# A change to a kernel

A Trainium2 kernel in raw Bass. Each change is traced through the code before it is run; then its result is given, and at the end why.

## The inputs

From the reference program:

~~~python
D_MODEL = 1024
BATCH = 1
SEQ = 256
DEPTH = 2
CTX_LEN = 256
GRID_W = 64
EPS = 1e-6
BR_WIDTH = D_MODEL // 2
N_BRANCH = 3
DA_SUB = 64
DA_VDIM = 2 * DA_SUB
DA_HEADS = BR_WIDTH // DA_VDIM
DA_QK = DA_HEADS * 2 * DA_SUB
BLOCK_Q = 128
ROPE_BASE = 10000.0
ROPE_NF = DA_SUB // 4
HY_WIDTH = BR_WIDTH
HY_SHORT = 3
HY_BANDS = 16
HY_EMB = 1 + 2 * HY_BANDS
HY_HIDDEN = 64
HY_TARGET = 1e-2
HY_FAST_DECAY = 0.3
HY_SLOW_DECAY = 1.5
HY_MIN_DECAY = math.log(HY_TARGET) / HY_SLOW_DECAY
HY_MAX_DECAY = math.log(HY_TARGET) / HY_FAST_DECAY
GM_WIDTH = BR_WIDTH
GM_GROUPS = 8
GM_CHUNK = 128
COL_K = 0
COL_V = COL_K + DA_QK
COL_Q = COL_V + BR_WIDTH
COL_GA = COL_Q + DA_QK
COL_HY = COL_GA + BR_WIDTH
COL_GB = COL_HY + 3 * HY_WIDTH
COL_GM = COL_GB + BR_WIDTH
COL_GC = COL_GM + 2 * GM_WIDTH
COL_MG = COL_GC + BR_WIDTH
COL_END = COL_MG + N_BRANCH * D_MODEL
DEPTH_2 = 1
HEAD_DIM = 64
ROPE_DIM = HEAD_DIM // 4
ROPE_THETA = 500000.0
NORM_EPS = 1e-6
ATTN_SCALE = HEAD_DIM ** -0.5
def setup_inputs(seed=0):
    out = dict(first_inputs(seed))
    for name, value in second_inputs(seed + 1).items():
        if name != "x":
            out[name + "_2"] = value
    return out
def setup_inputs(seed=0):
    import zlib
    import numpy as np
    out = dict(_drawn_inputs(seed))
    spreads = {}
    factors = {'ada_b': 2.77,
     'da_lambda': 6.628,
     'da_subln': 5.5,
     'hy_short_b': 3.892,
     'gm_ln_g': 8.0,
     'gm_ln_b': 8.0,
     'gm_bs': 3.044,
     'nsa_q_gain_2': 6.534,
     'nsa_kc_gain_2': 8.0,
     'nsa_ks_gain_2': 8.0,
     'nsa_kw_gain_2': 8.0,
     'nsa_pe_k_2': 8.0,
     'nsa_pe_v_2': 3.997,
     'moba_q_gain_2': 6.482,
     'moba_k_gain_2': 7.4,
     'g_ple_2': 3.849}
    for name, (base, spread) in spreads.items():
        noise = np.random.default_rng([zlib.crc32(name.encode()), seed]).standard_normal(out[name].shape)
        drawn = base * np.exp(spread * noise) if base else spread * noise
        out[name] = __import__('jax').numpy.asarray(drawn.astype(out[name].dtype))
    for name, factor in factors.items():
        out[name] = (out[name] * factor).astype(out[name].dtype)
    return out
~~~

## The kernel

This version passes the check below. Parts that the changes do not touch are left out, as marked.

~~~python
import math
import numpy as np
import concourse.bass as bass
from concourse import mybir
F32 = mybir.dt.float32
F32R = mybir.dt.float32r
I32 = mybir.dt.int32
ACT = mybir.ActivationFunctionType
ALU = mybir.AluOpType
AXX = mybir.AxisListType.X
P = 128
D = 1024
# ... lines 13 to 43 left out
CONST_B = [("hy_z", 33, TOK)] + [(f"hy_{n}{l}", r, c) for l in range(DEPTH) for n, r, c in
           (("w1", 33, 64), ("b1", 64, 1), ("w2", 64, 64), ("b2", 64, 1), ("freq", 64, 2), ("sw", P, 48), ("bias", P, 4))] + \
# ... lines 46 to 67 left out
def plan():
# ... lines 69 to 93 left out
    for l in range(DEPTH):
# ... lines 95 to 102 left out
        for m in range(12):
            add("hy", l, m, n, 1)
# ... lines 105 to 177 left out
class Kernel:
# ... lines 179 to 223 left out
        if self.dry:
            return None, 0
        return self.sems[f"raw{t % RAW}"], 16 * (t // RAW + 1)
    def sb(self, name, shape, dt=F32):
        return self.nc.alloc_sbuf_tensor(name, shape, dt)
    def memory(self):
        nc, sb = self.nc, self.sb
        self.G = [nc.alloc_psum_tensor(f"gemm_bank{i}", [P, 512], F32) for i in range(4)]
        self.M = [nc.alloc_psum_tensor(f"misc_bank{i}", [P, 512], F32) for i in range(4)]
        self.raw = sb("raw", [P, RAW, 1024])
        self.whi = sb("whi", [P, SPLIT, 1024], F32R)
        self.wlo = sb("wlo", [P, SPLIT, 1024], F32R)
        self.x = sb("x", [P, KT, ALL])
        at = nc.sbuf_base
        self.hhi = sb("hhi", [P, KT, ALL], F32R)
        self.branch_out = nc.alloc_sbuf_tensor_at("branch_out", [P, KT, ALL], F32, offset=at)
        self.hlo = sb("hlo", [P, KT, ALL], F32R)
        at = nc.sbuf_base
        self.arena = sb("arena", [P, 24, ALL])
        self.arena_r = nc.alloc_sbuf_tensor_at("arena_r", [P, 24, ALL], F32R, offset=at)
        at = nc.sbuf_base
        self.y = sb("y", [P, 12, ALL])
        self.y_r = nc.alloc_sbuf_tensor_at("y_r", [P, 12, ALL], F32R, offset=at)
        self.tmp = sb("tmp", [P, 5, ALL])
        self.shared = sb("shared", [P, 2048])
        self.stat = sb("stat", [P, 40])
        self.sq_sum = sb("sq_sum", [P, ALL])
        self.hy_rs = sb("hy_rs", [P, BT])
        self.cond_w = sb("cond_w", [P, KT, 32])
        self.mods = [sb(f"mod{l}", [P, 24, 2]) for l in range(DEPTH)]
        self.modA = sb("modA", [P, KT, 2])
        self.subg = [sb(f"sub_gain{l}", [P, 1]) for l in range(DEPTH)]
        self.lam_t = self.tmp[:, 2, 0:128].rearrange("p (j d) -> p j d", j=2)
        self.lam_e = [sb(f"lam_e{l}", [P, 4]) for l in range(DEPTH)]
        self.pos = sb("pos", [P, TOK], I32)
        self.cmp_xh = sb("cmp_xh", [P, 16, 2 * NCMP], F32R)
        self.cmp_xl = sb("cmp_xl", [P, 16, 2 * NCMP], F32R)
        self.cmp_hid = sb("cmp_hid", [P, 2, 2 * NCMP])
        self.kc_t = sb("kc_t", [P, 2, 16])
        self.vc_t = sb("vc_t", [16, P])
        self.gate2 = sb("gate2", [P, 2, 24])
        self.const_0 = self.tmp[:, 0, 0:sum(c for _, _, c in CONST_0)]
        self.const_a = sb("const_a", [P, sum(c for _, _, c in CONST_A)])
        self.const_b = sb("const_b", [P, sum(c for _, _, c in CONST_B)])
        self.c = {}
        for whole, parts in ((self.const_0, CONST_0), (self.const_a, CONST_A), (self.const_b, CONST_B)):
            at = 0
            for name, rows, cols in parts:
                self.c[name] = whole[0:rows, at:at + cols]
                at += cols
        self.ident = self.c["ident"]
        self.cond = self.c["cond"].rearrange("p (k s) -> p k s", s=32)
        self.rope = self.c["rope"].rearrange("p (a t) -> p a t", a=2)
        self.rows = self.c["lambda"]
        self.lambdas = self.c["lambda"].rearrange("p (l j d) -> p l j d", l=DEPTH, j=4)
        self.sw = [self.c[f"hy_sw{l}"].rearrange("p (m j) -> p m j", j=4) for l in range(DEPTH)]
        self.head_sum = self.c["head_sum"].rearrange("p (n h) -> p n h", n=14)
        self.cmp_add = self.c["cmp_add"].rearrange("p (i n) -> p i n", i=2)
        self.dft = self.shared[:, 0:512].rearrange("p (a n) -> p a n", a=2)
        self.idft = self.shared[:, 512:1024].rearrange("p (a n) -> p a n", a=4)
        self.odd = self.shared[:, 1024:2048].rearrange("p (a n) -> p a n", a=2)
        a, y = self.arena, self.y
        self.freq = a[:, 20:24, :]
        self.K, self.Q, self.V = a[:, 12:16, :], a[:, 16:20, :], a[:, 20:24, :]
        self.hy_w3 = y[0:64, 4:6, :].rearrange("p a n -> p (a n)")
        self.decay = y[:, 6:8, :]
        self.kre, self.kim = y[:, 8:10, :], y[:, 10:12, :]
        self.wt = y[:, 4:6, :].rearrange("p a (b q) -> p (a b) q", q=TOK)
        self.ln_g, self.ln_b = a[:, 8, :], a[:, 9, :]
        self.gm_ws = a[:, 10:12, :].rearrange("p a (g q) -> p (a g) q", q=P)
        self.gm_bs = a[:, 12, :]
        self.head_spread = self.shared[0:32, 0:1792].rearrange("p (a n) -> p a n", a=14)
        self.ck_w2 = self.shared[:, 1792:1920].rearrange("p (a n) -> p a n", a=2)
        self.cv_w2 = self.shared[:, 1920:2048].rearrange("p (a n) -> p a n", a=2)
        self.ple = y[:, 8, :]
        self.cos, self.sin = self.x[:, 6, TOK:ALL], self.x[:, 7, TOK:ALL]
        self.mask = self.y[:, 9, 0:2 * P]
        self.Z = a[:, 0:8, :].rearrange("p a (b t) -> p (a b) t", t=TOK)
        self.cmp_X = y[:, 10, 0:32 * NCMP].rearrange("p (a n) -> p a n", a=16)
        self.cmp_pair = self.tmp[:, 2, 0:2 * P].rearrange("p (g t) -> p g t", g=2)
        self.cmp_rows, self.cmp_lin = self.tmp[0:2 * NCMP, 3, 0:256], self.tmp[0:2 * NCMP, 3, 256:512]
        self.VM, self.VS = a[:, 8:10, :], a[:, 10:12, :]
        self.bsel = [a[:, 18 + n // 2, (n % 2) * TOK:(n % 2) * TOK + TOK] for n in range(12)] + [y[:, n, TOK:ALL] for n in range(4, 8)]
        self.hr = self.tmp[0:32, 4, 0:TOK]
        self.factor = self.x[:, 3, TOK:TOK + 64].rearrange("p (i j a c) -> p i j a c", i=2, j=4, a=2)
        self.gates = self.x[:, 3, TOK + 64:TOK + 128].rearrange("p (i j a c) -> p i j a c", i=2, j=4, a=2)
        self.YN = y[:, 0:2, :].rearrange("p a (b t) -> p (a b) t", t=TOK)
        self.YM = y[:, 2:4, :].rearrange("p a (b t) -> p (a b) t", t=TOK)
        self.E = [a[:, 12 + ab, :].rearrange("p (b t) -> p b t", t=TOK) for ab in range(2)]
        self.E2 = a[:, 14, :].rearrange("p (b t) -> p b t", t=TOK)
        self.PT = [a[:, 15 + ab, :].rearrange("p (b k q) -> p b k q", b=2, k=2) for ab in range(2)]
        self.PT2 = a[:, 17, :].rearrange("p (b k q) -> p b k q", b=2, k=2)
        self.PTc = y[0:NCMP, 11, 0:2 * P].rearrange("p (b q) -> p b q", b=2)
        self.Ec = y[:, 11, 2 * P:2 * P + 32].rearrange("p (b n) -> p b n", b=2)
        self.diag = [self.x[:, 0:3, TOK + ab * P:TOK + ab * P + P] for ab in range(2)]
        self.astat = [self.stat[:, 12 * ab:12 * ab + 12] for ab in range(2)]
        self.acc2 = a[:, 0:8, TOK:ALL]
        self.ah = self.arena_r[:, 0:11, :].rearrange("p a (b t) -> p (a b) t", t=TOK)
        self.al = self.arena_r[:, 11:22, :].rearrange("p a (b t) -> p (a b) t", t=TOK)
        self.ph, self.pl = self.arena_r[:, 22, :], self.arena_r[:, 23, :]
        self.out_banks = self.G + self.M
        self.mh, self.ml = self.arena_r[:, 0:8, :], self.arena_r[:, 8:16, :]
    def three(self, out, w_hi, w_lo, r_hi, r_lo, first, last):
        mm = self.pe.matmul
        mm(out, w_lo, r_hi, start=first, stop=False)
        mm(out, w_hi, r_lo, start=False, stop=False)
        return mm(out, w_hi, r_hi, start=False, stop=last)
    def pe_bank(self, use):
        if use >= 4:
            self.pe.wait_ge(*self.at("evac", use - 4))
        return self.G[use % 4]
    def pe_part(self, T, part):
        s = T.t % SPLIT
        if part == 0:
            self.pe.wait_ge(*self.at("tile_lo", T.t))
            self.pe_bank(T.use)
        for k in range(PARTS[part], PARTS[part + 1]):
            c = slice(k * P, (k + 1) * P)
            m = self.three(self.G[T.use % 4][:, 0:T.n], self.whi[:, s, c], self.wlo[:, s, c], self.hhi[:, k, 0:T.n], self.hlo[:, k, 0:T.n], k == 0, k == KT - 1)
        if part == 2:
            m.then_inc(*self.mark("tile_used", "used", T.t))
    def pe_some(self, T, a, b):
        s = T.t % SPLIT
        if a == 0:
# ... lines 348 to 353 left out
            m.then_inc(*self.mark("tile_used", "used", T.t))
# ... lines 355 to 367 left out
    def pe_tiles(self, n):
        for _ in range(n):
            self.pe_tile(self.tiles[self.pe_next])
            self.pe_next += 1
    def pe_tile(self, T):
# ... lines 373 to 389 left out
        elif kind in ("k", "q", "hy", "gu", "gate", "esel", "zc", "head", "bgate", "wout", "wout2", "ffu", "pgate"):
# ... lines 391 to 452 left out
        m.then_inc(*self.mark("tile_used", "used", T.t))
# ... lines 454 to 499 left out
    def tap_rows(self, l):
        b = 16 if l else 0
        return self.arena[:, b:b + 4, :], self.arena[:, b + 4:b + 8, :], self.y[:, 0:4, :] if l else self.arena[:, 8:12, :]
# ... lines 503 to 551 left out
                m.then_inc(*self.mark("tile_used", "used", T.t))
# ... lines 553 to 570 left out
                m.then_inc(*self.mark("tile_used", "used", T.t))
# ... lines 572 to 582 left out
            m.then_inc(*self.mark("tile_used", "used", T.t))
# ... lines 584 to 626 left out
    def pe_attention(self, l):
# ... lines 628 to 631 left out
        self.pe_tiles(1)
        for u in range(n):
            (q_off, k_off, nkeys), h, i = units[u]
            nkt = nkeys // P
            if l:
                self.pe_tiles(FILL[0][u])
            else:
                T = self.tiles[self.pe_next]
                self.pe_part(T, u % 2)
            if u + 1 < n:
                self.pe_scores(l, u + 1)
            if l == 0 and u % 2:
                self.pe_next += 1
                self.pe_tiles(2)
            pe.wait_ge(*self.at("weights", l, u))
            if u:
                pe.wait_ge(*self.at("wt", l, u - 1))
            for kt in range(nkt):
                m = pe.transpose(self.M[2][:, kt * P:(kt + 1) * P], self.tmp[:, 2, kt * P:(kt + 1) * P], self.ident)
            m.then_inc(*self.mark("pe_att", "w_turned", l, u))
            if l:
                self.pe_tiles(FILL[1][u])
            elif u % 2:
                self.pe_part(T, 2)
            elif u in (4, 8, 12):
                self.pe_turn(*self.LATE_ADA[u // 4 - 1])
            if i == 1:
                pe.wait_ge(*self.at("wt", l, u))
                if u == 1:
                    pe.wait_ge(*self.at("evac", self.tiles[self.first["v", l]].use + 3))
                if u > 1:
                    pe.wait_ge(*self.at("pv_out", l, u - 2))
                for kt in range(nkt):
                    m = pe.matmul(self.M[3][:, 0:TOK], self.V[:, k_off // P + kt, h * P:(h + 1) * P], self.wt[:, kt, :], start=(kt == 0), stop=(kt == nkt - 1))
                m.then_inc(*self.mark("pe_att", "pv", l, u))
        nq = 2 if l else 4
        if l == 0:
            self.pe_tiles(1)
            self.pe_turn(*self.LATE_ADA[3])
        else:
            self.pe_tiles(1)
        pe.wait_ge(*self.at("exp", l, n - 1, 1))
        for h in range(HEADS):
            pe.wait_ge(*self.at("head_sq", l, h))
            for q in range(nq):
                e = h * nq + q
                m = pe.matmul(self.M[0][0:16, 0:P], self.c["mean_col"][:, 15 - e:31 - e], self.tmp[:, (0, 1, 3, 4)[h], q * P:(q + 1) * P], start=(e == 0), stop=(e == HEADS * nq - 1))
            m.then_inc(*self.mark("pe_att", "head_sum", l, h))
        self.pe_tiles(1)
        pe.wait_ge(*self.at("head_r", l))
        r = self.tmp[0:16, 2, 0:P]
        for h in range(HEADS):
            b = self.M[1 + h % 2]
            if h >= 2:
                pe.wait_ge(*self.at("head_out", l, h - 2))
            for q in range(nq):
                e = h * nq + q
                m = pe.matmul(b[:, q * P:(q + 1) * P], self.ident[0:16, e:e + 1].broadcast_to([16, P]), r, start=True, stop=True)
            m.then_inc(*self.mark("pe_att", "head_spread", l, h))
    def pe_conv(self, l):
        pe, seqs = self.pe, 1 if l else 2
        hy, ut, freq = self.arena[:, 0:12, :], self.arena[:, 12:16, :], self.freq
        self.pe_tiles(1)
        pe.wait_ge(*self.at("head_out", l, 3))
        pe.wait_ge(*self.landed("idft"))
        pe.wait_ge(*self.at("x1v", l, 3))
        for s in range(seqs):
            for t in range(2):
                b = self.M[(2 * s + t) % 4]
                for c in range(BT):
                    m = pe.transpose(b[:, c * P:(c + 1) * P], hy[:, 4 + c, s * TOK + t:(s + 1) * TOK:2], self.ident)
                m.then_inc(*self.mark("pe_conv", "u_turned", l, 2 * s + t))
        self.pe_tiles(1)
        pe.wait_ge(*self.at("ut", l, 2 * seqs - 1))
        for s in range(seqs):
            if s:
                pe.wait_ge(*self.at("conv_y", l, s - 1, BT - 1))
# ... lines 709 to 715 stand in the diff
                for par in range(2):
                    pe.matmul(b[:, par * P:(par + 1) * P], freq[:, par, ch], self.idft[:, 2 * par, :], start=True, stop=False)
                    m = pe.matmul(b[:, par * P:(par + 1) * P], freq[:, 2 + par, ch], self.idft[:, 2 * par + 1, :], start=False, stop=True)
                m.then_inc(*self.mark("pe_conv", "inv", l, s, c))
            if s + 1 < seqs:
                self.pe_tiles(1)
    def pe_gmlp(self, l):
        pe, ntt = self.pe, 2 if l else 4
        vt = self.arena[:, 20:24, :]
        for t in range(ntt):
            self.pe_tiles(LN_FILL[l][t])
            if l == 0 and t == 2:
                self.pe_turn(1, 2)
            pe.wait_ge(*self.at("ln", l, t))
            if t == 0:
                pe.wait_ge(*self.landed(f"gm_ws{l}"))
                pe.wait_ge(*self.at("conv_y", l, 0 if l else 1, BT - 1))
            for j in range(BT):
                for g in range(2):
                    half = slice(g * 64, g * 64 + 64)
                    m = pe.matmul(self.M[t][half, j * P:(j + 1) * P], vt[:, t, j * P + g * 64:j * P + g * 64 + 64], self.gm_ws[:, 2 * j + g, :], start=True, stop=True, tile_position=(0, g * 64))
            m.then_inc(*self.mark("pe_gmlp", "mix", l, t))
    def pe_block1(self, l):
        n = TOK if l else ALL
        if l == 0:
            self.pe_first()
        self.pe_tiles(1)
        for a, b in ROPE:
            self.pe_rope(l, a, b)
            self.pe_tiles(1)
        if l == 0:
# ... lines 747 to 753 stand in the diff
            self.pe_turn(1, 3)
        self.pe_tiles(6 + (28 if l else 36))
        for o in range(KT):
            self.pe_tiles(1)
            if l == 0 and o in (2, 5):
                self.pe_turn(1, 4 + o // 3)
            if l == 0 and o in WOUT_ADA:
                self.pe_tiles(2)
            if o:
                self.pe_sum(("out", l), o - 1, n)
            if l == 0 and o in (0, 2):
                self.pe_hidden(1, o // 2)
            if l == 0 and o == 4:
                self.pe_taps(1)
        if l == 0:
            self.pe.wait_ge(*self.at("taps", 1))
        self.pe_sum(("out", l), KT - 1, n)
        if l == 0:
            self.pe_tap_norm(1)
            self.pe_spec(1)
            self.pe_cross()
            return
        self.pe.wait_ge(*self.at("rstd", ("out", l)))
        for k in range(KT):
            self.pe_sum(("res", l), k, n)
    def pe_head(self, n):
        pe = self.pe
        pe.wait_ge(*self.at("head_z", n))
        pe.wait_ge(*self.at("head_zsq", n))
        if n >= 2:
            pe.wait_ge(*self.at("head_rot", n - 2))
        pe.matmul(self.M[0][0:32, 0:TOK], self.head_sum[:, n, :], self.tmp[:, 0, (n % 2) * TOK:(n % 2 + 1) * TOK], start=(n == 0), stop=(n == 13)).then_inc(*self.mark("pe_head", "head_ms", n))
        pe.matmul(self.M[2 + n % 2][:, 0:TOK], self.c["perm2"], self.Z[:, self.SLOTS[n], :], start=True, stop=True).then_inc(*self.mark("pe_head", "head_turn", n))
    def pe_heads(self, count):
        for _ in range(count):
            n = self.tiles[self.pe_next].j
            self.pe_tiles(1)
            if n:
                self.pe_head(n - 1)
    def pe_spread(self, a, b):
        for m in range(a, b):
            n = self.SPREAD[m]
            self.pe.wait_ge(*(self.at("head_rot", 12 + m) if m < 2 else self.at("spread_mul", m - 2)))
            self.pe.matmul(self.M[2 + m % 2][:, 0:TOK], self.head_spread[:, n, :], self.hr, start=True, stop=True).then_inc(*self.mark("pe_head", "spread", m))
            self.pe_tiles(1)
    def pe_att2(self, s):
        i, j, ab = self.steps[s]
        pe, mm = self.pe, self.pe.matmul
        A, B = self.M[2 * ab], self.M[2 * ab + 1]
        nk, r, q_ = P * (i + 1), slice(ab * 64, ab * 64 + 64), slice(i * P, (i + 1) * P)
        if s >= 2:
            pe.wait_ge(*self.at("y_moba", s - 2))
        for kind, (qt, kt) in enumerate(((j, 6), (j, 7), (8 + j, 12 + j))):
            bank, c = (A, kind * nk) if kind < 2 else (B, 0)
            mm(bank[:, c:c + nk], self.Z[r, qt, q_], self.Z[r, kt, 0:nk], start=True, stop=True)
        mm(B[:, TOK:TOK + NCMP], self.Z[r, j, q_], self.kc_t[r, 0, 0:NCMP], start=True, stop=True).then_inc(*self.mark("pe_att2", "scores2", s))
    def pe_att2_turn(self, s):
        i, j, ab = self.steps[s]
# ... lines 812 to 940 left out
    def act_tiles(self, n, split=True):
        for _ in range(n):
            if split:
                self.act_hi()
            self.act_tile(self.tiles[self.act_done])
            self.act_done += 1
    def act_tile(self, T):
# ... lines 948 to 976 left out
        elif kind == "hy":
            act.wait_ge(*self.at("used", T.t))
            act.activation(self.arena[:, j, 0:n], b[:, 0:n], ACT.Identity, bias=self.sw[l][:, j, 3:4], scale=self.sw[l][:, j, 1:2]).then_inc(*self.mark("act_hy", "hy_mid", l, j))
# ... lines 980 to 990 left out
        elif kind == "esel":
            act.wait_ge(*self.at("used", T.t))
            act.activation(self.arena[:, j, TOK:ALL], b[:, 0:n], ACT.Tanh, scale=0.5).then_inc(*self.mark("act_evac", "evac", T.use))
# ... lines 994 to 1081 left out
        self.act_tiles(8, split=False)
        for l in range(DEPTH):
            act.activation(self.lam_e[l][:, 0:2], self.lam_e[l][:, 0:2], ACT.Exp).then_inc(*self.mark("act_mod", "lam_exp", l))
        self.act_tiles(4, split=False)
# ... lines 1086 to 1088 left out
        self.act_tiles(1, split=False)
        self.act_tiles(3)
        self.act_tap_sq(0)
        self.act_tiles(2)
        self.act_tap_root(0)
        self.act_tiles(1)
        for part in range(2):
            self.act_kern(0, part)
        self.act_tiles(1)
        self.act.wait_ge(*self.landed("const_b"))
    def act_exps(self, l, u):
        nkeys, c = self.units(l)[u][0][2], 10 * (u % 2)
        self.act.wait_ge(*self.at("maxima", l, u))
        for m in range(2):
            self.act.activation(self.tmp[:, m, 0:nkeys], self.M[m][:, 0:nkeys], ACT.Exp, bias=self.stat[:, c + 2 + m:c + 3 + m], scale=0.125, accum_out=self.stat[:, c + 4 + m:c + 5 + m]).then_inc(*self.mark("act_exp", "exp", l, u, m))
    def act_attention(self, l):
        act, units = self.act, self.units(l)
        n = len(units)
        self.act_exps(l, 0)
        self.act_tiles(1)
        for u in range(n):
            (q_off, k_off, nkeys), h, i = units[u]
            nkt = nkeys // P
            if l:
                self.act_tiles(FILL[0][u])
            elif u % 2 == 0:
                self.act_hi()
            act.wait_ge(*self.at("w_turned", l, u))
            act.activation(self.wt[:, 0:nkt, i * P:(i + 1) * P], self.M[2][:, 0:nkt * P].rearrange("p (k q) -> p k q", k=nkt), ACT.Copy).then_inc(*self.mark("act_att", "wt", l, u))
            if u + 1 < n:
                self.act_exps(l, u + 1)
            if l:
                self.act_tiles(FILL[1][u])
            elif u % 2:
                self.act_tiles(1, split=False)
                self.act_tiles(2)
            if i == 1:
                act.wait_ge(*self.at("pv", l, u))
                act.activation(self.y[:, h, q_off:q_off + TOK], self.M[3][:, 0:TOK], ACT.Copy).then_inc(*self.mark("act_att", "pv_out", l, u))
        nt = TOK if l else ALL
        act.wait_ge(*self.at("pv_out", l, n - 1))
        for h in range(HEADS):
            act.activation(self.tmp[:, (0, 1, 3, 4)[h], 0:nt], self.y[:, h, 0:nt], ACT.Square).then_inc(*self.mark("act_att", "head_sq", l, h))
        self.act_tiles(1)
        act.wait_ge(*self.at("head_sum", l, HEADS - 1))
        act.activation(self.tmp[0:16, 2, 0:P], self.M[0][0:16, 0:P], ACT.Sqrt, bias=self.c["eps"][0:16, :]).then_inc(*self.mark("act_att", "head_root", l))
    def act_conv(self, l):
        act, seqs = self.act, 1 if l else 2
        self.act_tiles(2)
        for i in range(2 * seqs):
            act.wait_ge(*self.at("u_turned", l, i))
            act.activation(self.arena[:, 12 + i, :], self.M[i][:, :], ACT.Copy).then_inc(*self.mark("act_conv", "ut", l, i))
        self.act_tiles(1)
        for c in range(BT):
            act.activation(self.y[:, 4 + c, 0:seqs * TOK], self.arena[:, 4 + c, 0:seqs * TOK], ACT.Identity, bias=self.c["zero"], scale=self.c[f"hy_bias{l}"][:, c:c + 1]).then_inc(*self.mark("act_conv", "biased", l, c))
        for s in range(seqs):
            for part in range(2):
                act.wait_ge(*self.at("fwd", l, s, part, 1))
# ... lines 1147 to 1153 stand in the diff
        return self.stat[:, 20:20 + 2 * ntt].rearrange("p (t v) -> p t v", v=2), self.stat[:, 28:28 + ntt]
    def act_gmlp(self, l):
        act, ntt = self.act, 2 if l else 4
        moments, roots = self.ln_moments(ntt)
        if l == 0:
            self.act_hi()
        act.wait_ge(*self.at("ln_var", l, ntt - 1))
        act.activation(roots, moments[:, :, 1], ACT.Sqrt, bias=self.c["eps"]).then_inc(*self.mark("act_gmlp", "ln_root", l))
        for t in range(ntt - 1):
            self.act_tiles(LN_FILL[l][t])
        if l == 0:
            self.act_tiles(1, split=False)
        self.act_tiles(LN_FILL[l][-1] - (l == 0))
    def act_h(self, l):
        for k in range(KT):
            if l == 0 and k % 2:
                self.act_h_sum(k)
            self.act.wait_ge(*self.at("h_sum", l, k))
            t = self.tmp[:, (0, 1, 3, 4)[k % 4], :]
            if l == 0:
                m = self.act.activation(self.hhi[:, k, :], t, ACT.Copy)
            else:
                for s in range(2):
                    c = slice(s * TOK, (s + 1) * TOK)
                    m = self.act.activation(self.hhi[:, k, c], t[:, c], ACT.Identity, bias=self.mods[l][:, k, s:s + 1])
            m.then_inc(*self.mark("act_half", "h_hi", l, k))
            if l == 0 and k in (1, 2):
                self.act_hi()
    def act_h_sum(self, k):
        act, t = self.act, self.tmp[:, (0, 1, 3, 4)[k % 4], :]
        act.wait_ge(*self.at("normed", k))
        act.wait_ge(*self.at("mod", 0))
        if k >= 4:
            act.wait_ge(*self.at("h", 0, k - 4))
        for s in range(2):
            c = slice(s * TOK, (s + 1) * TOK)
            m = act.activation(t[:, c], self.arena[:, 12 + k, c], ACT.Identity, scale=self.modA[:, k, s:s + 1], bias=self.mods[0][:, k, s:s + 1])
        m.then_inc(*self.mark("act_h", "h_sum", 0, k))
    def act_hn(self, gain):
        for k in range(KT):
            self.act.wait_ge(*self.at("hn_sum", gain, k))
            self.act.activation(self.hhi[:, k, 0:TOK], self.tmp[:, (0, 1, 3, 4)[k % 4], 0:TOK], ACT.Copy).then_inc(*self.mark("act_half", "hn_hi", gain, k))
    def act_cross_sq(self, s, k):
        self.act.wait_ge(*self.at("x_new", 0, s, k))
        if k >= 2:
            self.act.wait_ge(*self.at("summed", ("res", 0, s), k - 2))
        self.act.activation(self.tmp[:, k % 2, self.half(s)], self.x[:, k, self.half(s)], ACT.Square).then_inc(*self.mark("act_sq", "sq", ("res", 0, s), k))
    def act_cross_root(self, stage, s):
        self.act.activation(self.tmp[:, 2, self.half(s)], self.M[0][:, self.half(s)], ACT.Sqrt, bias=self.c["eps"]).then_inc(*self.mark("act_root", "root", stage, s))
    def act_cross_h(self, s):
        for k in range(KT):
            self.act.wait_ge(*self.at("h_sum", 1, s, k))
            self.act.activation(self.hhi[:, k, self.half(s)], self.tmp[:, (0, 1, 3, 4)[k % 4], self.half(s)], ACT.Identity, bias=self.mods[1][:, k, s:s + 1]).then_inc(*self.mark("act_half", "h_hi", 1, s, k))
    def act_cross(self):
        act = self.act
        act.wait_ge(*self.at("summed", ("out", 0), KT - 1))
        for s in range(2):
            self.act_cross_root(("out", 0), s)
        self.act_tap_root(1)
        self.act_hi()
        for k in range(KT):
            self.act_cross_sq(0, k)
            if k in (3, 5):
                self.act_kern(1, (k - 3) // 2)
        act.wait_ge(*self.at("summed", ("res", 0, 0), KT - 1))
        self.act_cross_root(("res", 0), 0)
        act.wait_ge(*self.at("mod", 1))
        self.act_cross_h(0)
        for i in range(4):
            for k in CROSS_SQ[i]:
                self.act_cross_sq(1, k)
            self.act_tiles(1)
        act.wait_ge(*self.at("summed", ("res", 0, 1), KT - 1))
        self.act_cross_root(("res", 0), 1)
        self.act_cross_h(1)
    def act_block1(self, l):
        act, n = self.act, TOK if l else ALL
        if l:
            self.act_tiles(1, split=False)
            self.act_tiles(4)
            for i in range(2):
                act.wait_ge(*self.at("trig_arg", i))
                act.activation((self.cos, self.sin)[i], self.tmp[:, 3, 0:TOK], ACT.Sin).then_inc(*self.mark("act_filter", "trig", i))
                self.act_tiles(1 if i else 2)
        else:
            act.wait_ge(*self.at("mod", l))
            self.act_h(l)
            self.act_first()
            self.act_tiles(4)
        if l == 0:
# ... lines 1244 to 1250 stand in the diff
        act.wait_ge(*self.at("evac", self.tiles[self.act_done - 1].use))
        self.act_merged(l, KT - 1, n)
        for o in range(KT):
            if o == 5 - 4 * l:
                act.activation(self.stat[:, 38:39], self.c["eps"], ACT.Sqrt, bias=self.c["zero"])
            self.act_tiles(3 if l == 0 and o in WOUT_ADA else 1)
            if l == 0 and o in (1, 3):
                self.act_hidden(1, o // 2)
            if l == 0 and o == 6:
                self.act_tap_sq(1)
        if l == 0:
            self.act_cross()
            return
        self.act_root(("out", l), n)
        for k in range(KT):
            act.wait_ge(*self.at("x_new", l, k))
            self.act_sq(("res", l), k, n, self.x[:, k, 0:n]).then_inc(*self.mark("act_sq", "sq", ("res", l), k))
    def act_pair(self, which, z):
        act = self.act
        for g in range(2):
            for par in range(2):
                m = act.activation(self.cmp_pair[par * 64:par * 64 + 64, g, :], self.Z[g * 64:g * 64 + 64, z, par::2], ACT.Copy)
        m.then_inc(*self.mark("act_cmp", "cmp_pair", which))
        act.wait_ge(*self.at("cmp_x", which))
        act.activation(self.cmp_xh[:], self.cmp_X, ACT.Copy).then_inc(*self.mark("act_cmp", "cmp_hi", which))
    def act_cmp_turn(self, which):
        use = self.extra["turn", which]
        self.act.wait_ge(*self.at("cmp_turned", which))
        self.act.activation(self.cmp_hid[:], self.G[use % 4][:, 0:4 * NCMP].rearrange("p (o n) -> p o n", o=2), ACT.Copy, scale=0.5).then_inc(*self.mark("act_evac", "evac", use))
        self.also("hid2", which)
    def act_att2_turn(self, s):
        i, j, ab = self.steps[s]
        act, n, A, B = self.act, i + 1, self.M[2 * ab], self.M[2 * ab + 1]
        act.wait_ge(*self.at("turned2", s))
        if s >= 2:
            act.wait_ge(*self.at("pv2", s - 2))
        act.activation(self.PT[ab][:, :, 0:n, :], A[:, :].rearrange("p (b k q) -> p b k q", b=2, k=2)[:, :, 0:n, :], ACT.Copy)
        act.activation(self.PT2[:, ab, 0:n, :], B[:, 0:TOK].rearrange("p (k q) -> p k q", k=2)[:, 0:n, :], ACT.Copy)
        act.activation(self.PTc[:, ab, :], B[0:NCMP, TOK:TOK + P], ACT.Copy).then_inc(*self.mark("act_att2", "copied2", s))
    def act_att2_exps(self, s):
        i, j, ab = self.steps[s]
        act, A, B, st, nk = self.act, self.M[2 * ab], self.M[2 * ab + 1], self.astat[ab], P * (i + 1)
        act.wait_ge(*self.at("maxima2", s))
        if s >= 2:
            act.wait_ge(*self.at("turned2", s - 2))
        for c, (dst, src) in enumerate(((self.E[ab][:, 0, 0:nk], A[:, 0:nk]), (self.E[ab][:, 1, 0:nk], A[:, nk:2 * nk]),
                                        (self.E2[:, ab, 0:nk], B[:, 0:nk]), (self.Ec[:, ab, 0:NCMP], B[:, TOK:TOK + NCMP]))):
            m = act.activation(dst, src, ACT.Exp, bias=st[:, c:c + 1], scale=self.factor[:, i, j, ab, c:c + 1], accum_out=st[:, 4 + c:5 + c])
        m.then_inc(*self.mark("act_exp", "exp2", s))
    def act_block2(self):
        act, b, kc, kc_r = self.act, self.M[1], self.kc_t[:, 0, 0:NCMP], self.kc_t[:, 1, 0:NCMP]
        self.act_root(("res", 1), TOK)
        self.act_hn("g_mix")
        act.activation(self.mask[:, 0:P], self.ident, ACT.Copy, scale=0.0)
        act.activation(self.mask[:, P:2 * P], self.c["causal"], ACT.Copy).then_inc(*self.mark("act_half", "mask"))
        self.act_tiles(2)
        act.wait_ge(*self.at("evac", self.tiles[self.act_done - 1].use))
        self.act_pair("k", 4)
# ... lines 1309 to 1394 left out
    def dve_tile(self, T):
        dve, kind, l, j, n = self.dve, T.kind, T.l, T.j, T.n
        b = self.G[T.use % 4]
        if kind == "hy":
            sw = self.sw[l]
            o3 = self.arena[:, j, 0:n].rearrange("p (s t) -> p s t", s=n // TOK)
# ... lines 1401 to 1423 left out
        elif kind == "term" and l and j[0] == 0:
            dve.wait_ge(*self.at("used", T.t))
            for o in range(2):
                k = 2 * j[1] + o
                dve.scalar_tensor_tensor(self.y[:, k, 0:n], self.arena[:, k, TOK:ALL], 1.0, self.G[(T.use + o) % 4][:, 0:n], ALU.add, ALU.mult).then_inc(*self.mark("dve_evac", "evac", T.use + o))
# ... lines 1429 to 1547 left out
    def dve_front(self):
# ... lines 1549 to 1559 left out
        for k in range(KT):
            v.tensor_tensor(self.arena[:, 12 + k, :], self.x[:, k, :], self.tmp[:, 2, :], ALU.mult).then_inc(*self.mark("dve_x", "normed", k))
# ... lines 1562 to 1593 left out
        for j in range(a, b):
            ap, rot = (self.K, self.Q)[j // 4][:, j % 4, 0:TOK], self.tmp[:, j % 2, 0:TOK]
            v.wait_ge(*self.at("rot_mm", l, j))
            v.tensor_tensor(rot, self.M[j % 4][:, 0:TOK], self.rope[:, 1, :], ALU.mult)
            self.own(v.tensor_tensor(ap, ap, self.rope[:, 0, :], ALU.mult))
            v.tensor_tensor(ap, ap, rot, ALU.add).then_inc(*self.mark("dve_rope", "roped", l, j))
    def dve_maxima(self, l, u):
        v, nkeys, c, st = self.dve, self.units(l)[u][0][2], 10 * (u % 2), self.stat
        v.wait_ge(*self.at("scores", l, u))
        v.tensor_reduce(st[:, c:c + 1], self.M[0][:, 0:nkeys], AXX, ALU.max, negate=True)
        self.own(v.tensor_reduce(st[:, c + 1:c + 2], self.M[1][:, 0:nkeys], AXX, ALU.max, negate=True))
        v.tensor_scalar(st[:, c + 2:c + 4], st[:, c:c + 2], 0.125, None, ALU.mult).then_inc(*self.mark("dve_att", "maxima", l, u))
    def dve_attention(self, l):
        v, st, units = self.dve, self.stat, self.units(l)
        n = len(units)
        v.wait_ge(*self.at("lam", l))
        self.dve_maxima(l, 0)
        self.dve_tiles(1)
        for u in range(n):
            nkeys, c = units[u][0][2], 10 * (u % 2)
            v.wait_ge(*self.at("exp", l, u, 1))
            self.own(v.reciprocal(st[:, c + 6:c + 8], st[:, c + 4:c + 6]))
            v.tensor_tensor(st[:, c + 7:c + 8], st[:, c + 7:c + 8], self.lam_e[l][:, 3:4], ALU.mult)
            self.own(v.tensor_scalar(self.tmp[:, 0, 0:nkeys], self.tmp[:, 0, 0:nkeys], st[:, c + 6:c + 7], None, ALU.mult))
            if u:
                v.wait_ge(*self.at("w_turned", l, u - 1))
            v.scalar_tensor_tensor(self.tmp[:, 2, 0:nkeys], self.tmp[:, 1, 0:nkeys], st[:, c + 7:c + 8], self.tmp[:, 0, 0:nkeys], ALU.mult, ALU.add).then_inc(*self.mark("dve_att", "weights", l, u))
            if l:
                self.dve_tiles(FILL[0][u])
            if u + 1 < n:
                self.dve_maxima(l, u + 1)
            if l:
                self.dve_tiles(FILL[1][u])
            elif u % 2:
                self.dve_lo()
                self.dve_lo()
            elif u:
                self.dve_tiles(2, split=False)
                self.dve_tiles(1)
            if l == 0 and u in (4, 8, 12):
                self.dve_turned(*self.LATE_ADA[u // 4 - 1])
                if u == 8:
                    self.dve_mod_gate(0)
        if l == 0:
            self.dve_tiles(2, split=False)
            self.dve_tiles(2)
            self.dve_turned(*self.LATE_ADA[3])
        if l:
            self.dve_tiles(1)
        nt = TOK if l else ALL
        v.wait_ge(*self.at("head_root", l))
        r = self.tmp[0:16, 2, 0:P]
        v.reciprocal(r, r).then_inc(*self.mark("dve_att", "head_r", l))
        self.dve_tiles(1)
        for h in range(HEADS):
            yh = self.y[:, h, 0:nt]
            v.wait_ge(*self.at("head_spread", l, h))
            v.scalar_tensor_tensor(yh, yh, self.subg[l][:], self.M[1 + h % 2][:, 0:nt], ALU.mult, ALU.mult).then_inc(*self.mark("dve_att", "head_out", l, h))
    def dve_conv(self, l):
        v, seqs = self.dve, 1 if l else 2
        n = seqs * TOK
        hy, freq, t = self.arena[:, 0:12, :], self.freq, self.tmp[:, 0:2, :]
        yre, yim = hy[:, 8:10, :], hy[:, 10:12, :]
        v.wait_ge(*self.at("evac", self.tiles[self.first["hy", l] + 11].use))
        for c in range(BT):
            v.tensor_tensor(hy[:, 4 + c, 0:n], hy[:, 4 + c, 0:n], hy[:, 8 + c, 0:n], ALU.mult).then_inc(*self.mark("dve_conv", "x1v", l, c))
        self.dve_tiles(2)
        v.wait_ge(*self.at("kern", l, 1))
        for s in range(seqs):
            if s:
                v.wait_ge(*self.at("inv", l, s - 1, BT - 1))
            for part in range(2):
                even, odd = self.M[2 * part][:, :], self.odd[:, part, :]
                v.wait_ge(*self.at("fwd", l, s, part, 0))
                v.wait_ge(*self.at("odd", l, s, part))
                v.tensor_tensor(freq[:, 2 * part, :], even, odd, ALU.add)
                if part:
                    m = v.scalar_tensor_tensor(freq[:, 3, :], even, -1.0, odd, ALU.mult, ALU.add)
                else:
                    m = v.tensor_tensor(freq[:, 1, :], even, odd, ALU.subtract)
                m.then_inc(*self.mark("dve_conv", "split", l, s, part))
            if l:
                self.dve_tiles(1)
            re, im = freq[:, 0:2, :], freq[:, 2:4, :]
            v.wait_ge(*self.at("split", l, s, 0))
            v.tensor_tensor(yre, re, self.kre, ALU.mult)
            v.wait_ge(*self.at("split", l, s, 1))
            v.tensor_tensor(yim, re, self.kim, ALU.mult)
            self.own(v.tensor_tensor(t, im, self.kim, ALU.mult))
            self.own(v.tensor_tensor(yre, yre, t, ALU.subtract))
            self.own(v.tensor_tensor(t, im, self.kre, ALU.mult))
            self.dve_tiles(1)
            v.tensor_tensor(freq[:, 0, :], yre[:, 0, :], yre[:, 1, :], ALU.add)
            self.own(v.tensor_tensor(yim, yim, t, ALU.add))
            v.tensor_tensor(freq[:, 1, :], yre[:, 0, :], yre[:, 1, :], ALU.subtract)
            v.tensor_tensor(freq[:, 2, :], yim[:, 0, :], yim[:, 1, :], ALU.subtract)
            v.tensor_tensor(freq[:, 3, :], yim[:, 0, :], yim[:, 1, :], ALU.add).then_inc(*self.mark("dve_conv", "spec", l, s))
            self.dve_tiles(2 if l else 1)
            o = slice(s * TOK, (s + 1) * TOK)
            for c in range(BT):
                yb = self.y[:, 4 + c, o]
                v.wait_ge(*self.at("inv", l, s, c))
                v.wait_ge(*self.at("biased", l, c))
                y2 = yb.rearrange("p (t b) -> p b t", b=2)
                self.own(v.scalar_tensor_tensor(y2, self.M[c][:, 0:TOK].rearrange("p (b t) -> p b t", b=2), self.hy_rs[:, c:c + 1], y2, ALU.mult, ALU.add))
                v.tensor_tensor(yb, yb, hy[:, c, o], ALU.mult).then_inc(*self.mark("dve_conv", "conv_y", l, s, c))
            if s + 1 < seqs:
                self.dve_tiles(1)
    def dve_norm(self, l, t):
        v, x = self.dve, self.V[:, t, :]
        moments, roots = self.ln_moments(2 if l else 4)
        self.own(v.scalar_tensor_tensor(x, x, moments[:, t, 0:1], self.ln_g, ALU.subtract, ALU.mult))
        v.scalar_tensor_tensor(x, x, roots[:, t:t + 1], self.ln_b, ALU.mult, ALU.add).then_inc(*self.mark("dve_gmlp", "ln", l, t))
    def dve_gmlp(self, l):
        v, st, ntt, early = self.dve, self.stat, 2 if l else 4, 1 if l else 2
        moments, roots = self.ln_moments(ntt)
        for t in range(ntt):
            v.wait_ge(*self.at("evac", self.tiles[self.first["gv", l]].use + t))
            raw = st[:, (8, 32)[t % 2]:(14, 38)[t % 2]]
            if t >= 2:
                v.wait_ge(*self.at("ln_var", l, t - 2))
            self.own(v.bn_stats(raw, self.V[:, t, :]))
            v.bn_aggr(moments[:, t, :], raw).then_inc(*self.mark("dve_gmlp", "ln_var", l, t))
# ... lines 1717 to 1755 left out
    def dve_h(self, l):
# ... lines 1757 to 1761 left out
        for k in range(KT + 1):
            if k < KT and (l or k % 2 == 0):
                t = self.tmp[:, slots[k % 4], :]
                for s in range(2):
                    c = slice(s * TOK, (s + 1) * TOK)
                    if l == 0:
                        m = v.tensor_scalar(t[:, c], self.arena[:, 12 + k, c], A[:, k, s:s + 1], mod[:, k, s:s + 1], ALU.mult, ALU.add)
# ... lines 1769 to 2100 left out
def _layout(i):
# ... lines 2102 to 2111 left out
    for l in range(DEPTH):
# ... lines 2113 to 2118 left out
        hy = _columns(w[:, 2048:3584])
        if l == 0:
            tiles.append(hy[0:2])
            for m in range(2, 10):
# ... lines 2123 to 2125 left out
                tiles[at] = np.concatenate([hy[m:m + 1], tiles[at][2 * (m % 2):2 * (m % 2) + 2]])
            tiles.append(hy[10:])
        else:
            tiles.append(hy)
# ... lines 2130 to 2270 left out
~~~

## The check

Each version is built for the chip and then run in the instruction-level simulator with its race detector on. The run must end, and the outputs must be finite and agree with the reference within bounds. A version can fail by a data race, a semaphore race, a deadlock, NaN or inf, wrong values, a read of memory that it has not written, or a refusal by the build. The simulator fills memory that was never written with NaN and refuses most reads of bytes that still belong to an earlier tile.

## Change 1, to the kernel above

~~~diff
--- before.py
+++ after.py
@@ -709,7 +709,7 @@
             for part in range(2):
                 for par in (1, 0):
                     pe.matmul(self.M[2 * part + par][:, :], self.dft[:, par, part * P:(part + 1) * P], ut[:, 2 * s + par, :], start=True, stop=True).then_inc(*self.mark("pe_conv", "fwd", l, s, part, par))
-            self.pe_tiles(4 if l else 2)
+            self.pe_tiles(4 if l else 3 - s)
             pe.wait_ge(*self.at("spec", l, s))
             for c in range(BT):
                 b, ch = self.M[c], slice(c * P, (c + 1) * P)
@@ -747,7 +747,7 @@
             self.pe_tiles(1)
         self.pe_attention(l)
         self.pe_conv(l)
-        self.pe_tiles(4 if l else 1)
+        self.pe_tiles(4 * l)
         self.pe_gmlp(l)
         self.pe_tiles(2)
         if l == 0:
@@ -1147,7 +1147,7 @@
                 if s:
                     act.wait_ge(*self.at("split", l, s - 1, part))
                 act.activation(self.odd[:, part, :], self.M[2 * part + 1][:, :], ACT.Copy).then_inc(*self.mark("act_conv", "odd", l, s, part))
-            self.act_tiles(4 if l else 2)
+            self.act_tiles(4 if l else 3 - s)
             if s + 1 < seqs:
                 self.act_tiles(1)
     def ln_moments(self, ntt):
@@ -1244,7 +1244,7 @@
             self.act_tiles(1)
         self.act_attention(l)
         self.act_conv(l)
-        self.act_tiles(4 if l else 1)
+        self.act_tiles(4 * l)
         self.act_gmlp(l)
         act.wait_ge(*self.at("gm_y", l, 1 if l else 3))
         self.act_tiles(8 + (28 if l else 36))
~~~

### Trace

1. The hunks, in order.
 - `pe_conv`: `pe_tiles(4 if l else 3 - s)`, so for l=0 three weight tiles before `spec(0,0)` and two before `spec(0,1)`.
 - `pe_block1`: `pe_tiles(4 * l)`, so no tile after `pe_conv(0)`.
 - `act_conv`: the same count on the scalar queue, after the `odd` copies.
 - `act_block1`: `act_tiles(4 * l)`.
 - Touched: G banks, `whi`/`wlo` slots, `used`, `evac`, `tile_lo`. For l=1 the counts are unchanged.

2. Do the totals still agree? Tiles are counted from the start of attention, l=0. PE attention is 1 + 8·3 + 1 + 1 = 27. Conv was 1+1+2+1+2 = 7 plus 1 after, giving 35; it is now 1+1+3+1+2 = 8 plus 0, again 35. ACT attention is 1+24+1 = 26; conv was 2+1+2+1+2 = 8 plus 1, now 2+1+3+1+2 = 9 plus 0. Both end at 35, so later tiles keep their numbers.

3. Does ACT outrun PE? New PE order: 28, `u_turned`, 29, `fwd(0)`, 30–32, `spec(0)`, `inv(0)`, 33, `conv_y(0)`, `fwd(1)`, 34–35, `spec(1)`, `inv(1)`. New ACT order: 27–28, `ut`, 29, `odd(0)`, 30–32, 33, `odd(1)`, 34–35. `odd(0)` is issued before ACT asks for tile 30, and `odd(1)` before 34. No cycle arises between these two queues.

4. Can tile 32 starve for `tile_lo` before `spec(0)`? DVE attention makes 1+16+7+2+1 = 27 low splits, taking each splitting `dve_tiles` trip as one. Conv adds 2 and 1 before `spec(0)`, so with lead L the count is L+30, and tile 32 needs L ≥ 2. The passing attention already requires that. At u=2 `pe_part(T, 0)` needs tile 5 before `pe_scores(l, 3)`, while DVE waits for those scores in `dve_maxima(l, 3)` having made only 1+2 splits. So L+3 ≥ 5, and the split supply holds.

5. High splits: ACT, stopped at tile t, has already issued its split for t. The old code offered the same high splits while DVE worked towards L+30, and PE releases slots no later than before. Supply is unchanged.

6. Which tile crossed a boundary? Tile 32 moved ahead of `inv(0)`. Tile 35 moved from after all `inv(1)` matmuls to before `spec(1)`. What do the tiles near 35 write? `dve_gmlp` waits `self.tiles[self.first["gv", l]].use + t` and reads `self.V[:, t, :]` at full width, so gv fills G banks by token tile and is evacuated to `self.V = a[:, 20:24, :]`. That is also `self.freq = a[:, 20:24, :]`, the operand of the inverse transforms.

7. Where does gv end? ACT waits `ln_var(l, ntt-1)` in `act_gmlp` before any further `act_tiles`, so gv evacuated on ACT must be finished by tile 35. For l=1 exactly four tiles sat between conv and gmlp, which is what a 1024×512 weight occupies in slots of 128×1024. For l=0 this suggests 32–35, with 35 completing the sums. The lines of `plan`, and the gv branch of `act_tile`, are left out, so this is inferred from the waits.

8. What ordered the gv evacuation behind the `freq` reads? In the old order tile 35's `used` was incremented after `inv(0,1,3)` on PE, and the Trainium skill says matmuls start and complete in program order. So a wait on `used(35)` covered the inverse reads. In the new order `used(35)` precedes `pe.wait_ge(*self.at("spec", l, s))` for s=1. ACT, past `odd(1)`, can then write arena rows 20–23 while DVE writes `freq[:, 0, :]` to `freq[:, 3, :]` and PE reads `freq[:, par, ch]`. No printed ACT wait on `inv(1)` precedes this.

9. Bank supply for tile 32: if it opens the gv group it needs all four G banks. DVE has evacuated through 30 before `spec(0)`. If DVE owned tile 31, a cycle would follow; the owner is not printed, so this stays a lesser suspicion.

10. Weighing: counts, splits and queue order hold. The most exposed consequence is the last gv evacuation, now released before the second sequence's inverse transforms have used the same SBUF rows. A hidden explicit wait would close it, but the old placement made one unnecessary. Forecast: a data race on arena rows 20–23, with moderate confidence.

Verdict before the run: it fails with a data race (chance of passing: 39 in 100).

### Result

The version failed with a data race.

~~~text
RaceCondition: Single-core race (core 0)
WRITE(arena) without proper synchronization with prior op READ(arena) which is PE instruction #1065, but this WRITE is only synchronized with PE instructions through #1064.
Prior Instruction I-1345 :  PE Matmult wait:S[dve_conv]>=14 out=[dt.float32@misc_bank0_set:[[512, 128], [1, 128]]] in=[dt.float32@shared_set+512:[[2048, 128], [1, 128]], dt.float32@arena_set+10240:[[12288, 128], [1, 128]]] start_tensor_calc=True stop_tensor_calc=False tile_size=(128, 128) tile_position=(0, 0) 
Current Instruction I-9873 : ACT Activation wait:S[tile_used]>=64 out=[dt.float32@arena_set+10240:[[12288, 128], [1, 512]]] in=[dt.float32@gemm_bank0_set:[[512, 128], [1, 512]], 0, 1, 0] func=ActivationFunctionType.Gelu  update:S[act_evac]++1
~~~

## Trying a fix

Step 8 found this fault. The message's ACT Gelu write from `gemm_bank0` to `arena` +10240 is row 20; PE #1065 reads `freq[:, 0, ch]` there after `dve_conv` 14, `spec(0,1)`. ACT's `tile_used` 64 no longer covers `inv(0,1,3)`; a wait on it must precede tile 35's evacuation.

~~~diff
--- before.py
+++ after.py
@@ -1148,7 +1148,11 @@
                     act.wait_ge(*self.at("split", l, s - 1, part))
                 act.activation(self.odd[:, part, :], self.M[2 * part + 1][:, :], ACT.Copy).then_inc(*self.mark("act_conv", "odd", l, s, part))
-            self.act_tiles(4 if l else 3 - s)
+            self.act_tiles(4 if l else 3 - 2 * s)
             if s + 1 < seqs:
                 self.act_tiles(1)
+            elif l == 0:
+                self.act_hi()
+                act.wait_ge(*self.at("inv", l, s, BT - 1))
+                self.act_tiles(1, split=False)
     def ln_moments(self, ntt):
         return self.stat[:, 20:20 + 2 * ntt].rearrange("p (t v) -> p t v", v=2), self.stat[:, 28:28 + ntt]
~~~

The wait puts all four rows of the gv evacuation after the last inverse matmul, and that one after `spec(0,1)`. ACT still handles two tiles there, so the total stays 35. `act_hi` comes before the wait, and `odd(0,1)` was issued earlier, so nothing that leads to `inv(0,1,3)` should need ACT again. Left-out split and load waits are the risk of a deadlock, and a later race may have been hidden; both look small. Chance of passing: 88 in 100.

The patched version passed the check.

The run confirms that the repaired order is clean in the simulator; the patched version was not run on a chip. The patch cures the fault: ACT's write now waits for `inv(0,1,3)`, and the moved tiles stay. It gives up the overlap of that evacuation with the last inverse matmuls. That tile 35 carries all four gv rows was inferred from left-out lines. Moving tile 35 back to after the convolution on both queues, with the count for s=1 lowered by one so that the total stays 35, is another place to mend; it was not run.

## Why change 1 failed

The rule comes from the code and the message: a wait covers only the work ordered before its increment. In the passing kernel the last gv tile followed the inverse matmuls on PE, and matmuls complete in program order, so the wait for that tile covered their reads too, with no wait on `inv` written on ACT.

A run on the chip could be harmed: the Trainium skill's overview calls unsynchronised access by parallel engines a real hazard, and the Gelu can overwrite the spectrum.

The trace in hindsight. Step 8 decided it. The reported write is the first row of the evacuation that step 10 forecasts for rows 20–23. The counts hold when redone: 35 tiles on PE and on ACT, 30 low splits before `spec(0)`, and L ≥ 2 from the attention. Step 6 leaves out tile 33, which moved ahead of the `fwd` matmuls of s=1. Step 7's span 32–35 rested on left-out lines; the message confirms a write to the first gv row and its wait on a tile, not the span. Step 5 rested on unseen split code. Step 9's cycle is false whoever owns tile 31: DVE marks `spec(0)` without waiting for tile 32, and its next `dve_tiles(1)` reaches tile 31 before DVE waits for `inv`. That trip also adds a low split, so in step 4 tile 32 needs only L ≥ 1. The patched version keeps the same tile order, so the doubts of steps 4, 5 and 9 about starvation or a cycle are settled for the simulator.

To carry over. When a filler matmul tile moves ahead of other matmuls, list what its completion increment used to cover, and check whether its evacuation, or any other work that waits on that increment, writes bytes that those matmuls still read, here SBUF rows under another name.
